# A change to a kernel

A Trainium2 kernel in Tile. Each change is traced through the code before it is run; then its result is given, and at the end why.

## The inputs

From the reference program:

~~~python
D_MODEL = 1024
BATCH = 1
SEQ = 512
DEPTH = 1
DEC_BATCH = 1
DEC_SEQ = 1024
PAST_LEN = 128
EPS = 1e-6
CHUNK = 64
CONV_K = 5
D_FF = 4 * D_MODEL
GLA_HEADS = 4
GLA_DK = D_MODEL // 16
GLA_DV = D_MODEL // 8
GLA_RANK = 16
GLA_NORMALIZER = 16.0
GDN_HEADS = 4
GDN_DH = D_MODEL // 8
SSD_DINNER = D_MODEL
SSD_HEADDIM = 64
SSD_HEADS = SSD_DINNER // SSD_HEADDIM
SSD_GROUPS = 2
SSD_HPG = SSD_HEADS // SSD_GROUPS
SSD_DSTATE = 64
GLA_QK = GLA_HEADS * GLA_DK
GLA_V = GLA_HEADS * GLA_DV
GDN_W = GDN_HEADS * GDN_DH
SSD_CONV_CH = SSD_DINNER + 2 * SSD_GROUPS * SSD_DSTATE
D_MIX = GLA_V + GDN_W + SSD_DINNER
IN_SPLITS = (GLA_QK, GLA_QK, GLA_V, GLA_V, 2 * GLA_RANK,
             3 * GDN_W, GDN_W, 2 * GDN_HEADS, 2 * GDN_HEADS,
             SSD_DINNER, SSD_CONV_CH, 2 * SSD_HEADS)
D_IN_PROJ = 2 * GLA_QK + 2 * GLA_V + 2 * GLA_RANK + 4 * GDN_W + 4 * GDN_HEADS + SSD_DINNER + SSD_CONV_CH + 2 * SSD_HEADS
kernel_name = "hymba_style_bidir_gla_gdn_ssd_encoder"
~~~

The reference program's inputs, by name, type and shape:

~~~text
x_prompt: float32 [1, 512, 1024]
x_sample: float32 [1, 1024, 1024]
norm_mix_w: float32 [1, 1024]
w_in: float32 [1, 1024, 5968]
gla_gk_up: float32 [1, 2, 16, 256]
gla_gk_bias: float32 [1, 2, 256]
gla_norm_w: float32 [1, 128]
gdn_conv_w: float32 [1, 5, 1536]
gdn_A_log: float32 [1, 2, 4]
gdn_dt_bias: float32 [1, 2, 4]
gdn_norm_w: float32 [1, 128]
ssd_conv_w: float32 [1, 5, 1280]
ssd_conv_b: float32 [1, 1280]
ssd_A_log: float32 [1, 2, 16]
ssd_dt_bias: float32 [1, 2, 16]
ssd_D: float32 [1, 16]
ssd_norm_w: float32 [1, 1024]
w_out: float32 [1, 2048, 1024]
norm_mlp_w: float32 [1, 1024]
w_up: float32 [1, 1024, 4096]
w_down: float32 [1, 4096, 1024]
norm_f_w: float32 [1024]
~~~

## The kernel

This version passes the check below. Parts that the changes do not touch are left out, as marked.

~~~python
import math
import heapq
from contextlib import ExitStack, contextmanager
import concourse.bass as bass
import concourse.tile as tile
from concourse import mybir
from concourse._compat import with_exitstack
F32 = mybir.dt.float32
F32R = mybir.dt.float32r
AF = mybir.ActivationFunctionType
ALU = mybir.AluOpType
PSUM = bass.MemoryType.PSUM
DRAM = bass.MemoryType.DRAM
P = 128
D = 1024
KT = 8
EPS = 1e-6
NEG = -1.0e30
LEAD = 47
WHOLE, HALVES = (slice(0, 512),), (slice(0, 256), slice(256, 512))
XN = 5
G_SMALL = 0
G_GDN = 1
G_SB, G_SC = 17, 18
G_SSD = 19
G_GLA = 35
NG = 47
C_NMIX, C_NMLP, C_NF = 0, 8, 16
C_GTAP = 24
C_STAP = 84
C_SBIAS = 134
C_GLAN, C_GDNN = 144, 145
C_SSDN, C_SSDD = 146, 154
C_GBIAS, C_ALOG, C_SGN, C_MDT, C_KEEP = 162, 163, 164, 165, 166
C_UPB = 167
NPK = 171
class Buf:
    def __init__(self, name, shape, dtype, ring=None, real=None, track=True):
        self.name, self.shape, self.dtype, self.ring, self.real, self.track = name, tuple(shape), dtype, ring, real, track
        self.acc = []
        self.slot = self.last = None
        self.left = 0
class V:
    def __init__(self, buf, off, ap, box, dmap, dtype):
        self.buf, self.off, self.ap, self.box, self.dmap, self.dtype = buf, off, tuple(ap), tuple(box), dmap, dtype
    @staticmethod
    def of(buf):
        ap, st = [], 1
        for n in reversed(buf.shape):
            ap.append((st, n))
            st *= n
        nd = len(buf.shape)
        return V(buf, 0, reversed(ap), [(0, n) for n in buf.shape], tuple(range(nd)), buf.dtype)
    @property
    def shape(self):
        return tuple(n for _, n in self.ap)
    def __getitem__(self, idx):
# ... lines 58 to 60 left out
        for i, (st, n) in enumerate(self.ap):
            x = idx[i] if i < len(idx) else slice(None)
            d = self.dmap[i]
            if isinstance(x, int):
# ... lines 65 to 82 left out
    def rearrange(self, pat, **sz):
        lhs, rhs = (self._parse(x) for x in pat.split("->"))
        one = {}
        assert len(lhs) == len(self.ap)
        for g, (st, n), d in zip(lhs, self.ap, self.dmap):
            known = math.prod(sz[k] for k in g if k in sz)
            for k in g:
                if k not in sz:
                    sz[k] = n // known
            cur = st * n if st else 0
            for k in g:
                cur = cur // sz[k] if st else 0
                one[k] = (cur, sz[k], d if len(g) == 1 else None)
        ap, dm = [], []
        for g in rhs:
            st, n, d = one[g[-1]]
            for k in reversed(g[:-1]):
                s2, n2, _ = one[k]
                assert n2 == 1 or s2 == st * n or n == 1, pat
                if n == 1:
                    st = s2
                n *= n2
            ap.append((st, n))
            dm.append(d if len(g) == 1 else None)
        return V(self.buf, self.off, ap, self.box, tuple(dm), self.dtype)
# ... lines 108 to 121 left out
    def to_broadcast(self, shape):
        ap = [(0, m) if n == 1 and m != 1 else (st, n) for (st, n), m in zip(self.ap, shape)]
        assert tuple(n for _, n in ap) == tuple(shape)
        return V(self.buf, self.off, ap, self.box, (None,) * len(ap), self.dtype)
    def bitcast(self, dt):
        return V(self.buf, self.off, self.ap, self.box, self.dmap, dt)
    def free(self):
        return math.prod(n for _, n in self.ap[1:])
    def real(self):
        r = bass.AP(tensor=self.buf.real.tensor, offset=self.off, ap=[list(x) for x in self.ap])
        return r if self.dtype == self.buf.dtype else r.bitcast(self.dtype)
# ... lines 133 to 136 left out
    def __init__(self, name, width, n, side, space=None, more=0, after=None, look=0):
        self.name, self.width, self.n, self.side, self.space, self.more, self.after, self.look = (
            name, width, n, side, space, more, after, look)
        self.base = n
        self.order = []
        self.next = 0
        self.slots = None
        self.blocked = []
TABLES = {AF.Tanh: ("exp_and_others",), AF.Exp: ("exp_and_others", "natural_log_exp_and_others"),
          AF.Ln: ("natural_log",), "Ln+Exp": ("natural_log_exp_and_others", "natural_log")}
class Rec:
    def __init__(self):
        self.ops, self.lane, self.rings, self.uid, self.shift = [], "dense", {}, 0, 0
    def ring(self, name, width, n, side="left", **kw):
        self.rings[name] = Ring(name, width, n, side, **kw)
    def tile(self, ring, shape, dtype=F32, name="t"):
        self.uid += 1
        r = self.rings[ring]
        assert math.prod(shape[1:]) <= r.width, (name, shape)
        b = Buf(f"{name}_{self.uid}", shape, dtype, r)
        r.order.append(b)
        return V.of(b)
    def engine(self, name):
        return Eng(self, name)
class Eng:
    def __init__(self, rec, name):
        self._rec, self._name = rec, name
# ... lines 164 to 202 left out
    def _covers(v):
        return math.prod(n for _, n in v.ap) == math.prod(h - l for l, h in v.box)
# ... lines 205 to 231 left out
def ports(o):
    vs = [x for x in list(o.args) + list(o.kw.values()) if isinstance(x, V)]
    ins = [v for v in vs[1:] if v.free() > 1 and not (v.buf.ring is not None and v.buf.ring.space is not None)]
    return len(ins) > (0 if o.eng == "gpsimd" else 1)
LAT = {
# ... lines 237 to 242 left out
SLOT = {"tensor": 200.0, "scalar": 160.0, "vector": 140.0, "gpsimd": 85.0, "sync": 950.0}
DMAISS, DMAGO, DMABW = 475.0, 650.0, 360.0
SLACK = 100.0
TABLE = 1283.0
PATIENCE = 6000.0
GAIN = 1000.0
PORTS = 0.45
URGENT, LOADS = 70, 400
SMALL, SHARE = 600.0, 1.5
AHEAD = dict(dense=500, sample=500, mix=100000)
def schedule(rec):
# ... lines 254 to 289 left out
    table = [None]
    small = [0.0]
    order = []
    def switch(o):
        return o.act is not None and table[0] not in o.act
# ... lines 295 to 324 left out
    def push(e, i):
        heapq.heappush(hot[e][ops[i].lane == "mix"], (ops[i].key, i))
    def pop(e):
        dense, mix = hot[e]
        if dense and mix:
            o = ops[dense[0][1]]
            f = fronts[o.lane]
            if e == "tensor":
                first = dense if small[0] > SMALL else mix
            else:
                first = mix if f and o.pos > f[-1].pos + (LOADS if e == "sync" else URGENT) else dense
        else:
            first = dense or mix
        return heapq.heappop(first)[1]
    def enable(o):
        f = fronts[o.lane]
        if o.eng != "tensor" and f and o.pos > f[-1].pos + AHEAD[o.lane] and any(
                b.ring is not None and b.slot is None for b in o.bufs.values()):
            heapq.heappush(early[o.lane], (o.pos, o.idx))
            return
        t = slots(o)
        if t is not None:
            for e in o.flex or (o.eng,):
                if e not in o.queued:
                    o.queued.add(e)
                    heapq.heappush(cold[e], (max(t, o.ready), o.idx))
    def unblock(r):
        w, r.blocked = [o for o in r.blocked if not o.done], []
        for o in w:
            if any(b.ring is r and b.slot is None and b.pos > r.next + r.look + 2 for b in o.bufs.values()):
                r.blocked.append(o)
            else:
                o.stuck = False
                enable(o)
# ... lines 359 to 363 left out
    while n < len(ops):
# ... lines 365 to 444 left out
        if e == "tensor":
            small[0] = max(0.0, small[0] + (SHARE * c if c < 150.0 else -c))
        order.append(o)
        o.done = True
# ... lines 449 to 480 left out
def replay(tc, rec, order, pools):
    nc = tc.nc
    def conv(x):
        return x.real() if isinstance(x, V) else x
    with tc.manual_schedule():
        for o in order:
            for b in o.new:
                b.real = pools(b).tile(list(b.shape), b.dtype, tag=f"{b.ring.name}{b.slot}", name=b.name, bufs=1)
            if o.load:
                nc.scalar.preload_act_table_set(o.load)
            getattr(getattr(nc, o.eng), o.meth)(*[conv(x) for x in o.args], **{k: conv(x) for k, x in o.kw.items()})
@with_exitstack
def kernel_body(ctx, tc, xp_t, xs_t, w_in, w_out, w_up, w_down, par, up, out_p, out_s):
    rec = Rec()
    PE, DVE, ACT, POOL, SP, ANY = (
        rec.engine(x) for x in ("tensor", "vector", "scalar", "gpsimd", "sync", "either"))
    cp = ctx.enter_context(tc.tile_pool(name="cp", bufs=1))
    dp = ctx.enter_context(tc.tile_pool(name="dp", bufs=1, space=DRAM))
# ... lines 499 to 508 left out
    def const(shape, name):
        return V.of(Buf(name, shape, F32, real=cp.tile(list(shape), F32, name=name)))
    def dram(shape, name):
        return V.of(Buf(name, shape, F32, real=dp.tile(list(shape), F32, name=name)))
    def ext(ap):
        return V.of(Buf(ap.tensor.name, ap.shape, F32, real=ap, track=False))
    xp_t, xs_t, w_in, w_out, w_up, w_down, par, up, out_p, out_s = (
        ext(x) for x in (xp_t, xs_t, w_in, w_out, w_up, w_down, par, up, out_p, out_s))
    page = lambda shape, name: rec.tile("p", shape, F32, name)
    small = lambda shape, name: rec.tile("s", shape, F32, name)
    psm = lambda shape, name: rec.tile("m", shape, F32, name)
    psd = lambda name: rec.tile("d", [P, 512], F32, name)
    tmp = lambda name: rec.tile("e", [P, 512], F32, name)
    @contextmanager
    def lane(x):
        old, rec.lane = rec.lane, x
        yield
        rec.lane = old
    @contextmanager
    def shifted(n):
        rec.shift += n
        yield
        rec.shift -= n
    def mm(o, l, r, start=True, stop=True, **kw):
        PE.matmul(o, l, r, start=start, stop=stop, **kw)
    def act(o, i, f, **kw):
        ACT.activation(o, i, f, **kw)
    def copy(o, i, **kw):
        ACT.activation(o, i, AF.Copy, **kw)
    def tt(e, o, a, b, op):
        e.tensor_tensor(o, a, b, op=op)
    MUL, ADD, SUB = ALU.mult, ALU.add, ALU.subtract
    def stt(o, a, sc, b, op0, op1):
        DVE.scalar_tensor_tensor(o, a, sc, b, op0=op0, op1=op1)
    def bc(ap, shape):
        return ap.to_broadcast(shape)
    ident = const([P, P], "ident")
    POOL.memset(ident, 0.0)
    POOL.affine_select(ident, ident, pattern=[[-1, P]], compare_op=ALU.not_equal, fill=1.0, base=0,
                       channel_multiplier=1)
    ones = const([P, P], "ones")
    DVE.memset(ones, 1.0)
    onesr = V.of(Buf("onesr", (P, P), F32R, real=cp.tile([P, P], F32R, name="onesr")))
    copy(onesr, ones)
    pk = const([P, NPK], "pk")
    SP.dma_start(pk, par)
# ... lines 555 to 573 left out
    def mkseq(name, x, out, n):
        s = Seq()
        s.name, s.x, s.out, s.n = name, x, out, n
        s.C, s.nb = n // P, n // 512
        s.raw = [dram([P, n], f"raw_{name}_{g}") for g in range(NG)]
        s.mix = [dram([P, n], f"mix_{name}_{g}") for g in range(16)]
# ... lines 580 to 582 left out
        s.shr = [dram([P, s.C, 2, P], f"shr_{name}_{h}") for h in range(4)]
        s.pkd = [[dram([P, s.C, 4, P], f"pkd_{name}_{h}_{d}") for d in range(2)] for h in range(4)]
        s.nd = [[dram([P, s.C, P], f"nd_{name}_{h}_{d}") for d in range(2)] for h in range(4)]
        s.zt = [dram([2, s.C, 4, 32, 32], f"zt_{name}_{h}") for h in range(4)]
        s.xt = [dram([2, s.C, 4, 32, 32], f"xt_{name}_{h}") for h in range(4)]
        s.et = const([P, 4, 2, s.C], f"et_{name}")
        s.colt = const([P, s.C, 4, 24], f"col_{name}")
# ... lines 590 to 592 left out
    def piece(src):
        w = rec.tile("w", [P, 2, 512], F32R, "w")
        split(src, w, ANY)
        return w
    def wtile(src, nk=KT):
        st = rec.tile("wst", [P, nk * P], F32, "wst")
        SP.dma_start(st, src)
        return [piece(st[:, k:k + 512]) for k in range(0, nk * P, 512)]
    def split(src, hl, e):
        copy(hl[:, 0, :], src)
        tt(e, hl[:, 1, :], src, hl[:, 0, :].bitcast(F32), SUB)
    def colsum(ps, src, *parts):
        copy(parts[0], src)
        tt(ANY, parts[1], src, parts[0].bitcast(F32), SUB)
        for i in range(2):
            mm(ps, onesr, parts[i], i == 0, i == 1)
    def colsum_page(ps, src):
        colsum(ps, src, *(rec.tile("p", [P, 512], F32R, "cs") for _ in range(2)))
    def unit(ps, w, hs, nk=KT):
        n = 0
        for k in range(nk):
            a, b = (w[k // 4][:, i, k % 4 * P:(k % 4 + 1) * P] for i in range(2))
            hh, hl = hs[k][:, 0, :], hs[k][:, 1, :]
            for l, r in ((a, hh), (a, hl), (b, hh)):
                mm(ps, l, r, n == 0, n == 3 * nk - 1)
                n += 1
    def rsq(ps, dst, scale, b=None, room=None):
        act(dst, ps, AF.Ln, bias=eps, scale=scale, tables="Ln+Exp")
        act(dst, dst, AF.Exp, scale=-0.5, bias=(b if b is not None else 0.0))
        if room is not None:
            stt(room, dst, -0.5 * scale, dst, MUL, MUL)
            stt(room, ps, EPS / scale, room, ADD, MUL)
            stt(dst, room, 1.5, dst, ADD, MUL)
    def rms(src, sums=((DVE, (0, 1, 2, 3, 4, 5, 6)), (DVE, (7,))), n=512):
# ... lines 627 to 636 left out
        ps = psd("nps")[:, 0:n]
        mm(ps, ones, acc[0], True, False)
        mm(ps, ones, acc[1], False, True)
        rsq(ps, acc[0], 1.0 / D, room=acc[1])
        return acc[0]
    def norm_split(src, wcol, r=None):
        out = []
        for k in range(KT):
            h = tmp("nh")
            if r is None:
                DVE.tensor_scalar(h, src(k), col(wcol + k), None, op0=MUL)
            else:
                stt(h, src(k), col(wcol + k), r, MUL, MUL)
            hl = rec.tile("q4", [P, 2, 512], F32R, "h")
            split(h, hl, ANY)
            out.append(hl)
        return out
    def load(s, b, between=None):
        xt = []
        for k2 in range(4):
            x = rec.tile("q4", [P, 2, 512], F32, "xt")
            SP.dma_start(x, s.x[2 * k2:2 * k2 + 2, :, b * 512:(b + 1) * 512].rearrange("k p t -> p k t"))
            xt.append(x)
            if k2 == 0 and between:
                between()
        return lambda k: xt[k // 2][:, k % 2, :]
    def in_proj(p, s):
        n, rp, rs = [0], [], []
        def half():
            n[0] += 1
            return rec.tile("x" if n[0] <= XN else "q4", [P, 2, 512], F32R, "h")
        def features_prompt():
            x, h = [], []
            for k2 in range(4):
                x.append(rec.tile("q4", [P, 2, 512], F32, "xt"))
                SP.dma_start(x[k2], p.x[2 * k2:2 * k2 + 2].rearrange("k p t -> p k t"))
                for k in (2 * k2, 2 * k2 + 1):
                    hl, v = half(), x[k2][:, k % 2, :]
                    copy(hl[:, 0, :], v, scale=col(C_NMIX + k))
                    stt(hl[:, 1, :], v, col(C_NMIX + k), hl[:, 0, :].bitcast(F32), MUL, SUB)
                    h.append(hl)
            return x, h
        def sample_rms(b):
# ... lines 680 to 687 left out
            colsum(ps, acc, *(rec.tile("e", [P, 512], F32R, "cs") for _ in range(2)))
# ... lines 689 to 691 left out
        def features_sample(b):
            h = []
            r = sample_rms(b)
            for k in range(KT):
                v = tmp("xs")
                SP.dma_start(v, s.x[k, :, b * 512:(b + 1) * 512])
                stt(v, v, col(C_NMIX + k), r, MUL, MUL)
                hl = half()
                split(v, hl, ANY)
                h.append(hl)
            return h
        def out(q, g, b, w, h):
            ps = psd("ip")
            unit(ps, w, h)
            v = tmp("ev")
            if q is p:
                tt(DVE, v, ps, rp[0], MUL)
            else:
                copy(v, ps)
            SP.dma_start(q.raw[g][:, b * 512:(b + 1) * 512], v)
        w = wtile(w_in[0])
        x, hp = features_prompt()
        hs = []
        for g in range(LEAD):
# ... lines 716 to 720 left out
            if g == 0:
                rs.append(rec.tile("q4", [P, 2, 512], F32, "rb"))
# ... lines 723 to 729 left out
    def gates(s, b):
        sl = slice(b * 512, (b + 1) * 512)
        p = page([P, 512], "gp")
        SP.dma_start(p, s.raw[G_SMALL][:, sl])
        bs = slice(4 * b, 4 * b + 4)
        keep = page([64, 4, P], "keep")
        POOL.memset(keep, 1.0)
# ... lines 737 to 745 left out
        DVE.tensor_scalar(u, e, 1.0, None, op0=ADD)
# ... lines 747 to 752 left out
        tt(DVE, l, l, u, SUB)
        stt(l, y, 0.0, l, ALU.max, ADD)
        g = e
        DVE.tensor_scalar(g, l, coef[0:64, :], None, op0=MUL)
        DVE.tensor_scalar(l, l, 1.0e-18, None, op0=ALU.max)
        act(l, l, AF.Ln, tables="Ln+Exp")
        DVE.tensor_scalar(l, l, pk[0:64, C_MDT:C_MDT + 1], None, op0=MUL)
        cum = page([64, 4, P], "cum")
        fl = lambda t: t.rearrange("p c t -> p (c t)")
        kf, cf = fl(keep), fl(cum)
        DVE.tensor_tensor_scan(cf[0:32, :], kf[0:32, :], g[0:32, :], 0.0, op0=MUL, op1=ADD)
        DVE.tensor_tensor_scan(cf[32:64, ::-1], kf[32:64, ::-1], g[32:64, ::-1], 0.0, op0=MUL, op1=ADD)
        SP.dma_start(s.cumd[:, sl], cf)
        qa = page([P, 4, P], "qa")
        l3 = l.rearrange("p (c t) -> p c t", t=P)
        tt(DVE, qa[0:64], l3, cum, SUB)
        tt(DVE, l3[0:32], qa[0:32], bc(cum[0:32, :, P - 1:P], [32, 4, P]), ADD)
        tt(DVE, l3[32:64], qa[32:64], bc(cum[32:64, :, 0:1], [32, 4, P]), ADD)
        DVE.tensor_scalar(l, l, 80.0, None, op0=ALU.min)
        act(qa[64:128], l3, AF.Exp)
        pt = psm([P, 4, P], "pt")
        for c in range(4):
            PE.transpose(pt[:, c, :], qa[:, c, :], ident)
        copy(s.colt[:, bs], pt.rearrange("p c (g x) -> p c g x", x=32)[:, :, :, 0:24])
        for d in range(2):
            act(s.ecol[:, bs, d, :], s.colt[:, bs, d, 16:24], AF.Exp, scale=-1.0)
        DVE.tensor_scalar(s.neg[:, bs], s.ecol[:, bs, :, 0:4], -1.0, None, op0=MUL)
        ut = page([P, 512], "upt")
        for j in range(2):
            SP.dma_start(ut[64 + 32 * j:96 + 32 * j, :], up)
        for h in range(4):
            if h % 2 == 0:
                pus = [psm([P, 512], "up") for _ in range(2)]
                for j in range(2):
                    r = slice(64 + 32 * j, 96 + 32 * j)
                    mm(pus[j], ut[r, (h + j) * P:(h + j + 1) * P], p[r, :])
            pu = pus[h % 2]
            a = page([P, 512], "la")
            act(a, pu, AF.Abs, bias=col(C_UPB + h))
            act(a, a, AF.Exp, scale=-1.0)
            act(a, a, AF.Ln, bias=1.0, tables="Ln+Exp")
            v = page([P, 512], "lv")
            DVE.tensor_scalar(v, pu, col(C_UPB + h), 0.0, op0=ADD, op1=ALU.min)
            tt(DVE, v, v, a, SUB)
            SP.dma_start(s.lsd[h][:, sl], v)
    def conv(s, g, b, tap, bias):
        x = page([P, 516], "cx")
        lo, hi = 512 * b - 2, 512 * b + 514
        a, z = max(lo, 0), min(hi, s.n)
        if a > lo:
            POOL.memset(x[:, 0:a - lo], 0.0)
        if z < hi:
            POOL.memset(x[:, z - lo:516], 0.0)
        SP.dma_start(x[:, a - lo:z - lo], s.raw[g][:, a:z])
        y = page([P, 512], "cy")
        act(y, x[:, 0:512], AF.Identity, scale=tap(0), bias=(bias if bias is not None else zero))
        for i in range(1, 5):
            stt(y, x[:, i:i + 512], tap(i), y, MUL, ADD)
        t = x[:, 0:512]
        act(t, y, AF.Tanh)
        stt(y, t, 1.0, y, ADD, MUL)
        return y
    def rows(dst, s, r, b):
        src = s.cumd[r:r + 1, b * 512:(b + 1) * 512]
        SP.dma_start(dst, bc(src.rearrange("(o r) t -> o r t", o=1), [dst.shape[0], 1, 512]).rearrange("p r t -> p (r t)"))
    def mask(ap, d, fill):
        sg = 1 if d == 0 else -1
        POOL.affine_select(ap, ap, pattern=[[0, 4], [sg, P]], compare_op=ALU.is_ge, fill=fill, base=0,
                           channel_multiplier=-sg)
    def transp(f):
        pt = psm([P, 4, P], "tp")
        for c in range(4):
            PE.transpose(pt[:, c, :], f[:, c * P:(c + 1) * P], ident)
        return pt
    def to_tok(f, name="tok"):
        pt = transp(f)
        t = page([P, 4, P], name)
        copy(t, pt)
        return t
    def silu2(z):
        t = page([P, 512], "sz")
        act(t, z, AF.Tanh, scale=0.5)
        stt(z, t, 1.0, z, ADD, MUL)
    def head_out(s, b, o, gg, wcol, kt):
        sl = slice(b * 512, (b + 1) * 512)
        sq = page([P, 512], "hs")
        act(sq, o, AF.Square)
        ps = psm([P, 512], "hps")
        colsum_page(ps, sq)
        rsq(ps, sq, 1.0 / P)
        tt(DVE, sq, o, sq, MUL)
        gt = page([P, 512], "hg")
        SP.dma_start(gt, s.raw[gg][:, sl])
        silu2(gt)
        stt(gt, sq, wcol, gt, MUL, MUL)
        SP.dma_start(s.mix[kt][:, sl], gt)
    def states(s, dec, nh, dS):
        C = s.C
        m = P * C
        POOL.memset(dec[0:64, :, C - 1:C], 0.0)
        POOL.memset(dec[64:128, :, 0:1], 0.0)
        w = P // nh
        d0 = rec.tile("q", [P, nh, w, C], F32, "d0")
        copy(d0, bc(dec.rearrange("p h (o c) -> p h o c", o=1), [P, nh, w, C]))
        POOL.memset(dS[0:64, :, C - 1:C], 0.0)
        POOL.memset(dS[64:128, :, 0:1], 0.0)
        Sx = rec.tile("q", [P, P, C], F32, "Sx")
        POOL.memset(Sx[0:64, 0, 0:1], 0.0)
        POOL.memset(Sx[64:128, P - 1, C - 1:C], 0.0)
        f0 = d0.rearrange("p h x c -> p (h x c)")
        f1, fx = dS.rearrange("p x c -> p (x c)"), Sx.rearrange("p x c -> p (x c)")
        DVE.tensor_tensor_scan(fx[0:64, 1:m], f0[0:64, 0:m - 1], f1[0:64, 0:m - 1], 0.0, op0=MUL, op1=ADD)
        DVE.tensor_tensor_scan(fx[64:128, m - 2::-1], f0[64:128, m - 1:0:-1], f1[64:128, m - 1:0:-1], 0.0,
                               op0=MUL, op1=ADD)
        return Sx
    def gdn_pre(s, h, b):
        g0 = G_GDN + 4 * h
        sl = slice(b * 512, (b + 1) * 512)
        bs = slice(4 * b, 4 * b + 4)
        vf = conv(s, g0 + 2, b, lambda i: gtap(8 + h, i), None)
        vt = to_tok(vf)
        SP.dma_start(s.shr[h][:, bs, 1, :], vt)
        kf = conv(s, g0 + 1, b, lambda i: gtap(4 + h, i), None)
        qf = conv(s, g0, b, lambda i: gtap(h, i), None)
        for f, b_ in ((kf, None), (qf, lnq)):
            sq = page([P, 512], "l2")
            act(sq, f, AF.Square)
            ps = psm([P, 512], "l2p")
            colsum_page(ps, sq)
            rsq(ps, sq, 1.0, b_)
            tt(DVE, f, f, sq, MUL)
        SP.dma_start(s.shr[h][:, bs, 0, :], kf.rearrange("p (c t) -> p c t", t=P))
        kt = transp(kf)
        for d in range(2):
            kd = page([P, 4, P], "kd")
            wc = 64 + d * 32 + 16 + h
            tt(DVE, kd, kt, bc(s.colt[:, bs, wc // 32, wc % 32:wc % 32 + 1], [P, 4, P]), MUL)
            SP.dma_start(s.pkd[h][d][:, bs, 3, :], kd)
        L, N, A = [], [], []
        for d in range(2):
            R = page([P, 4, P], "R")
            rows(R.rearrange("p c t -> p (c t)"), s, d * 32 + 16 + h, b)
            e = page([P, 4, P], "eR")
            act(e, R, AF.Exp)
            POOL.tensor_copy(s.et[:, h, d, bs], e[:, :, (P - 1) * (1 - d)])
            tt(POOL, e, qf.rearrange("p (c t) -> p c t", t=P), e, MUL)
            SP.dma_start(s.pkd[h][d][:, bs, 2, :], e)
            mask(R, d, NEG)
            for c in range(4):
                cx = d * 32 + 16 + h
                act(R[:, c, :], R[:, c, :], AF.Exp, bias=s.colt[:, 4 * b + c, cx // 32, cx % 32:cx % 32 + 1])
            L.append(R)
            N.append(page([P, 4, P], "N"))
            A.append(page([P, 4, P], "A"))
        for c2 in range(2):
            ps = psm([P, 2, 2, P], "kk")
            for c in range(2):
                t0 = (2 * c2 + c) * P
                mm(ps[:, c, 0, :], kf[:, t0:t0 + P], kf[:, t0:t0 + P])
                mm(ps[:, c, 1, :], kf[:, t0:t0 + P], qf[:, t0:t0 + P])
            ls = slice(2 * c2, 2 * c2 + 2)
            for d in range(2):
                for c in range(2):
                    cl = 2 * c2 + c
                    stt(N[d][:, cl, :], ps[:, c, 0, :], s.ecol[:, 4 * b + cl, d, 4 + h:5 + h], L[d][:, cl, :], MUL, MUL)
                tt(DVE, A[d][:, ls, :], ps[:, :, 1, :], L[d][:, ls, :], MUL)
        for d in range(2):
            SP.dma_start(s.nd[h][d][:, bs, :], N[d])
            SP.dma_start(s.pkd[h][d][:, bs, 0, :], A[d])
            Dg = small([P, 4, 32], "Dg")
            for q in range(4):
                qs = slice(32 * q, 32 * q + 32)
                copy(Dg[qs], N[d][qs, :, qs])
            if d == 1:
                Dt = small([P, 4, 32], "Dt")
                DVE.transpose(Dt.rearrange("p c x -> p (c x)"), Dg.rearrange("p c x -> p (c x)"))
                Dg = Dt
            SP.dma_start(s.zt[h][d, bs].rearrange("c q r x -> (q r) c x"), Dg)
    def gdn_inv(s, hs):
        ni = 8 * s.C
        m = ni * len(hs)
        Z = rec.tile("q", [m, 32, 32], F32, "Z")
        X = rec.tile("q", [m, 32, 32], F32, "X")
        T = page([m, 256], "T")
        for i, h in enumerate(hs):
            SP.dma_start(Z[i * ni:(i + 1) * ni], s.zt[h].rearrange("d c q r x -> (d c q) r x"))
        POOL.memset(X, 0.0)
        POOL.memset(X.rearrange("p r x -> p (r x)")[:, ::33], 1.0)
        for r in range(31, 0, -1):
            w = 32 - r
            t3 = T[:, :r * w].rearrange("p (a b) -> p a b", b=w)
            tt(DVE, t3, bc(Z[:, 0:r, r:r + 1], [m, r, w]), bc(X[:, r:r + 1, r:], [m, r, w]), MUL)
            tt(DVE, X[:, 0:r, r:], X[:, 0:r, r:], t3, SUB)
        for i, h in enumerate(hs):
            SP.dma_start(s.xt[h].rearrange("d c q r x -> (d c q) r x"), X[i * ni:(i + 1) * ni])
    def gdn_merge(s, h, d, b):
        bs = slice(4 * b, 4 * b + 4)
        N = page([P, 4, P], "Nm")
        SP.dma_start(N, s.nd[h][d][:, bs])
        I0 = small([P, 4, 32], "I0")
        SP.dma_start(I0, s.xt[h][d, bs].rearrange("c q r x -> (q r) c x"))
        I1 = small([P, 4, 32], "I1")
        DVE.transpose(I1.rearrange("p c x -> p (c x)"), I0.rearrange("p c x -> p (c x)"))
        Yb, Yt = (I0, I1) if d == 0 else (I1, I0)
        t = page([P, 4, P], "TT")
        POOL.memset(t, 0.0)
        q32 = lambda q: slice(32 * q, 32 * q + 32)
        for q in range(4):
            copy(t[q32(q), :, q32(q)], Yb[q32(q)])
        pairs = ((0, 1), (2, 3)) if d == 0 else ((1, 0), (3, 2))
        ha, hb = (0, 1) if d == 0 else (1, 0)
        p12 = psm([P, 4, 4, 32], "q12")
        p1, p2 = p12[:, 0], p12[:, 1]
        for c in range(4):
            for x, y in pairs:
                mm(p1[q32(y), c, :], N[q32(x), c, q32(y)], Yt[q32(x), c, :], tile_position=(32 * x, 32 * y))
        q1 = small([P, 4, 32], "q1")
        for x, y in pairs:
            copy(q1[q32(y)], p1[q32(y)])
        p2 = psm([P, 4, 32], "q2")
        for c in range(4):
            for x, y in pairs:
                mm(p2[q32(x), c, :], q1[q32(y), c, :], Yb[q32(y), c, :], tile_position=(32 * y, 32 * x))
                mm(p2[q32(y), c, :], Yb[q32(y), c, :], q1[q32(y), c, :], tile_position=(32 * y, 32 * y))
        yt = page([P, 4, 64], "yt")
        x, y = pairs[ha]
        xa, xb = slice(32 * (x % 2), 32 * (x % 2) + 32), slice(32 * (y % 2), 32 * (y % 2) + 32)
        POOL.memset(yt[q32(x), :, xb], 0.0)
        copy(yt[q32(x), :, xa], Yt[q32(x)])
        copy(yt[q32(y), :, xb], Yt[q32(y)])
        DVE.tensor_scalar(yt[q32(y), :, xa], p2[q32(y)], -1.0, None, op0=MUL)
        for x, y in pairs:
            DVE.tensor_scalar(t[q32(x), :, q32(y)], p2[q32(x)], -1.0, None, op0=MUL)
        sa, sb = slice(64 * ha, 64 * ha + 64), slice(64 * hb, 64 * hb + 64)
        p3 = psm([P, 4, 64], "q3")
        for c in range(4):
            mm(p3[sb, c, :], N[sa, c, sb], yt[sa, c, :])
        q3 = page([P, 4, 64], "q3")
        copy(q3[sb], p3[sb])
        p4 = psm([P, 4, 64], "q4")
        for c in range(4):
            mm(p4[sa, c, :], q3[sb, c, :], t[sb, c, sb])
        DVE.tensor_scalar(t[sa, :, sb], p4[sa], -1.0, None, op0=MUL)
        SP.dma_start(s.pkd[h][d][:, bs, 1, :], t)
    def gdn_chain(s, hs):
        C = s.C
        o = {(h, b): page([P, 4, P], "o") for h in hs for b in range(s.nb)}
        S = {}
        for st in range(C):
            last = st == C - 1
            W = []
            for h in hs:
                for d in range(2):
                    c = st if d == 0 else C - 1 - st
                    pk_ = page([P, 4, P], "pk")
                    SP.dma_start(pk_, s.pkd[h][d][:, c])
                    sh = page([P, 2, P], "sh")
                    SP.dma_start(sh, s.shr[h][:, c])
                    W.append((h, d, c, [pk_[:, i, :] for i in range(4)], sh[:, 0, :], sh[:, 1, :]))
            rr, U = {}, {}
            for h, d, c, pk_, kf, vtok in W:
                rr[h, d] = vtok
                if st:
                    p1 = psm([P, P], "ks")
                    mm(p1, kf, S[h, d])
                    rr[h, d] = small([P, P], "r")
                    stt(rr[h, d], p1, s.neg[:, c, d, h:h + 1], vtok, MUL, ADD)
            for h, d, c, (A, TT, QD, kd), kf, vtok in W:
                p2 = psm([P, P], "tr")
                mm(p2, TT, rr[h, d])
                U[h, d] = small([P, P], "U")
                copy(U[h, d], p2, scale=s.ecol[:, c, d, 4 + h:5 + h])
            for h, d, c, (A, TT, QD, kd), kf, vtok in W:
                Sd = S.get((h, d))
                p3 = psm([P, P], "o")
                if st:
                    mm(p3, Sd, QD, True, False)
                if not last:
                    p4 = psm([P, P], "ds")
                    mm(p4, kd, U[h, d])
                    Sn = small([P, P], "S")
                    if st:
                        stt(Sn, Sd, s.et[:, h, d, c:c + 1], p4, MUL, ADD)
                    else:
                        DVE.tensor_copy(Sn, p4)
                    S[h, d] = Sn
                mm(p3, U[h, d], A, st == 0, True)
                oc = o[h, c // 4][:, c % 4, :]
                if st < C // 2:
                    copy(oc, p3)
                else:
                    tt(DVE, oc, oc, p3, ADD)
        for h in hs:
            for b in range(s.nb):
                head_out(s, b, o[h, b].rearrange("p c t -> p (c t)"), G_GDN + 4 * h + 3, hn[:, 1:2], 4 + h)
    def gdn_heads(s, hs):
        for h in hs:
            for b in range(s.nb):
                gdn_pre(s, h, b)
    def gdn_solve(s, hs):
        gdn_inv(s, hs)
        for h in hs:
            for d in range(2):
                for b in range(s.nb):
                    gdn_merge(s, h, d, b)
    def ssd(s):
        blk = range(s.nb)
        Bf = [conv(s, G_SB, b, lambda i: stap(8, i), sbias(8)) for b in blk]
        Cf = [conv(s, G_SC, b, lambda i: stap(9, i), sbias(9)) for b in blk]
        Btok = [to_tok(Bf[b]) for b in blk]
        pc = []
        for b in blk:
            pc.append([psm([P, 4, P], "cbp") for _ in range(2)])
            for c in range(4):
                cs = slice(c * P, (c + 1) * P)
                for g in range(2):
                    gs = slice(64 * g, 64 * g + 64)
                    mm(pc[b][g][:, c, :], Bf[b][gs, cs], Cf[b][gs, cs])
            for g in range(2):
                cbt = page([P, 4, P], "cb")
                copy(cbt, pc[b][g])
                pc[b][g] = cbt
        for g in range(2):
            gs = slice(64 * g, 64 * g + 64)
            Cd, cb, acc = [], [], []
            for b in blk:
                cd = page([P, 512], "Cd")
                for hf in range(2):
                    copy(cd[64 * hf:64 * hf + 64, :], Cf[b][gs, :])
                Cd.append(cd)
                cb.append(pc[b][g])
                acc.append(page([P, 512], "acc"))
            for t in range(4 * g, 4 * g + 4):
                ssd_tile(s, g, t, Btok, Cd, cb, acc)
            for b in blk:
                ps = psm([P, 512], "gps")
                colsum_page(ps, acc[b])
                rsq(ps, acc[b], 1.0 / 2048)
                SP.dma_start(s.rbs[g][:, b * 512:(b + 1) * 512], acc[b])
    def ssd_tile(s, g, t, Btok, Cd, cb, acc):
        C = s.C
        blk = range(s.nb)
        xf = [conv(s, G_SSD + 2 * t, b, lambda i: stap(t, i), sbias(t)) for b in blk]
        xtok = [to_tok(xf[b]) for b in blk]
        dS = rec.tile("q", [P, 2, 64, C], F32, "dS")
        dec = small([P, 2, C], "dec")
        Cx = {}
        for b in blk:
            ps = psm([P, 2, 2, 2, 64], "ds")
            Xw = [page([P, 2, 2, 2, 64], "Xw") for _ in range(2)]
            for hh in range(2):
                x = page([P, 4, P], "Cx")
                for d in range(2):
                    rows(x[64 * d:64 * d + 64].rearrange("p c t -> p (c t)"), s, d * 32 + 2 * t + hh, b)
                act(x, x, AF.Exp)
                POOL.tensor_copy(dec[0:64, hh, 4 * b:4 * b + 4], x[0:64, :, P - 1])
                POOL.tensor_copy(dec[64:128, hh, 4 * b:4 * b + 4], x[64:128, :, 0])
                tt(DVE, x, x, Cd[b].rearrange("p (c t) -> p c t", t=P), MUL)
                Cx[b, hh] = x
            for c2 in range(2):
                for d in range(2):
                    w0 = 64 + d * 32 + 2 * t
                    cs = slice(4 * b + 2 * c2, 4 * b + 2 * c2 + 2)
                    w = s.colt[:, cs, w0 // 32, w0 % 32:w0 % 32 + 2].rearrange("p c (h o) -> p c h o", o=1)
                    tt(POOL if d else DVE, Xw[c2][:, :, :, d, :],
                       xtok[b][:, 2 * c2:2 * c2 + 2].rearrange("p c (h x) -> p c h x", x=64), bc(w, [P, 2, 2, 64]), MUL)
                for j in range(2):
                    mm(ps[64 * j:64 * j + 64, c2].rearrange("p h d x -> p (h d x)"), Btok[b][:, 2 * c2 + j, 64 * g:64 * g + 64],
                       Xw[c2][:, j].rearrange("p h d x -> p (h d x)"))
            for j in range(2):
                for d in range(2):
                    copy(dS[64 * d:64 * d + 64, :, :, 4 * b + j:4 * b + 4:2].rearrange("p h x c -> p c h x"),
                         ps[64 * j:64 * j + 64, :, :, d, :])
        Sx = states(s, dec, 2, dS.rearrange("p h x c -> p (h x) c"))
        for b in blk:
            sl = slice(b * 512, (b + 1) * 512)
            ps = psm([P, 4, P], "y")
            eb = []
            for hh in range(2):
                E = []
                for d in range(2):
                    R = page([P, 4, P], "E")
                    cx = d * 32 + 2 * t + hh
                    rows(R.rearrange("p c t -> p (c t)"), s, cx, b)
                    mask(R, d, NEG)
                    for c in range(4):
                        act(R[:, c, :], R[:, c, :], AF.Exp, bias=s.colt[:, 4 * b + c, cx // 32, cx % 32:cx % 32 + 1])
                    E.append(R)
                tt(DVE, E[0], E[0], E[1], ADD)
                tt(DVE, E[0], E[0], cb[b], MUL)
                eb.append(E[0])
            for c in range(4):
                for first in (True, False):
                    for hh in range(2):
                        hs = slice(64 * hh, 64 * hh + 64)
                        if first:
                            mm(ps[hs, c, :], Sx[:, hs, 4 * b + c], Cx[b, hh][:, c, :], True, False)
                        else:
                            mm(ps[hs, c, :], xtok[b][:, c, hs], eb[hh][:, c, :], False, True)
            z = page([P, 512], "z")
            SP.dma_start(z, s.raw[G_SSD + 2 * t + 1][:, sl])
            y = page([P, 512], "y")
            stt(y, xf[b], col(C_SSDD + t), ps.rearrange("p c t -> p (c t)"), MUL, ADD)
            silu2(z)
            tt(DVE, z, z, y, MUL)
            SP.dma_start(s.mix[8 + t][:, sl], z)
            if t % 4 == 0:
                act(acc[b], z, AF.Square)
            else:
                act(y, z, AF.Square)
                tt(DVE, acc[b], acc[b], y, ADD)
    def gla_head(s, h):
        C = s.C
        blk = range(s.nb)
        g0 = G_GLA + 6 * (h // 2)
        hr = 64 * (h % 2)
        mid, tot, ko = (small([P, C], x) for x in ("mid", "tot", "ko"))
        qd, kd, vtok = [], [], []
        dS = rec.tile("q", [P, P, C], F32, "dS")
        keepg = page([P, 4, P], "keepg")
        POOL.memset(keepg, 1.0)
        POOL.memset(keepg[0:64, :, 0:1], 0.0)
        POOL.memset(keepg[64:128, :, P - 1:P], 0.0)
        for b in blk:
            sl = slice(b * 512, (b + 1) * 512)
            bs = slice(4 * b, 4 * b + 4)
            vf = page([P, 512], "vf")
            SP.dma_start(vf, s.raw[g0 + 2 + 2 * (h % 2)][:, sl])
            vtok.append(to_tok(vf))
            q, k, g, G = (page([P, 4, P], x) for x in ("q", "k", "g", "G"))
            fl = lambda t: t.rearrange("p c t -> p (c t)")
            SP.dma_start(fl(g), s.lsd[h][:, sl])
            for hf in range(2):
                hs = slice(64 * hf, 64 * hf + 64)
                SP.dma_start(fl(q)[hs], s.raw[g0][hr:hr + 64, sl])
                SP.dma_start(fl(k)[hs], s.raw[g0 + 1][hr:hr + 64, sl])
            kf, gf, Gf = fl(keepg), fl(g), fl(G)
            DVE.tensor_tensor_scan(Gf[0:64, :], kf[0:64, :], gf[0:64, :], 0.0, op0=MUL, op1=ADD)
            DVE.tensor_tensor_scan(Gf[64:128, ::-1], kf[64:128, ::-1], gf[64:128, ::-1], 0.0, op0=MUL, op1=ADD)
            POOL.tensor_copy(mid[0:64, bs], G[0:64, :, 63])
            POOL.tensor_copy(mid[64:128, bs], G[64:128, :, 64])
            POOL.tensor_copy(tot[0:64, bs], G[0:64, :, P - 1])
            POOL.tensor_copy(tot[64:128, bs], G[64:128, :, 0])
            tt(DVE, G, G, bc(mid[:, bs].rearrange("p (c o) -> p c o", o=1), [P, 4, P]), SUB)
            tt(DVE, ko[:, bs], tot[:, bs], mid[:, bs], SUB)
            sc = 1.0 / 16.0
            for x in (ko, mid, tot):
                act(x[:, bs], x[:, bs], AF.Exp, scale=sc)
            act(g, G, AF.Exp, scale=sc)
            act(G, G, AF.Exp, scale=-sc)
            stt(q, g, 0.125, q, MUL, MUL)
            tt(DVE, k, G, k, MUL)
            qd.append(q)
            kd.append(k)
            ktok = to_tok(fl(k))
            ps = psm([P, 4, P], "ds")
            for c in range(4):
                mm(ps[:, c, :], ktok[:, c, :], vtok[b][:, c, :])
            tt(DVE, dS[:, :, bs].rearrange("p x c -> p c x"), ps,
               bc(ko[:, bs].rearrange("p (c o) -> p c o", o=1), [P, 4, P]), MUL)
        Sx = states(s, tot.rearrange("p (h c) -> p h c", h=1), 1, dS)
        tt(DVE, Sx, Sx, bc(mid.rearrange("p (o c) -> p o c", o=1), [P, P, C]), MUL)
        for b in blk:
            pa = [psm([P, 4, P], "at") for _ in range(2)]
            for c in range(4):
                for d in range(2):
                    dh = slice(64 * d, 64 * d + 64)
                    mm(pa[d][:, c, :], kd[b][dh, c, :], qd[b][dh, c, :])
            at = []
            for d in range(2):
                a = page([P, 4, P], "at")
                copy(a, pa[d])
                mask(a, d, 0.0)
                at.append(a)
            tt(DVE, at[0], at[0], at[1], ADD)
            ps = psm([P, 4, P], "o")
            for c in range(4):
                mm(ps[:, c, :], vtok[b][:, c, :], at[0][:, c, :], True, False)
                mm(ps[:, c, :], Sx[:, :, 4 * b + c], qd[b][:, c, :], False, True)
            copy(at[1], ps)
            head_out(s, b, at[1].rearrange("p c t -> p (c t)"), g0 + 3 + 2 * (h % 2), hn[:, 0:1], h)
    def tail(s):
        blk = range(s.nb)
        sl = lambda b: slice(b * 512, (b + 1) * 512)
        x2 = [[rec.tile("q4", [P, 2, 512], F32, "x2") for _ in range(4)] for _ in blk]
        xk = lambda b, k: x2[b][k // 2][:, k % 2, :]
        for hf in range(2):
            rbs, hh = [], []
            for b in blk:
                if hf:
                    rbs.append(rec.tile("q4", [P, 2, 512], F32, "rb"))
                    for g in range(2):
                        SP.dma_start(rbs[b][:, g, :], s.rbs[g][:, sl(b)])
                hh.append([])
                for k in range(KT):
                    f = tmp("mf")
                    SP.dma_start(f, s.mix[hf * 8 + k][:, sl(b)])
                    if hf:
                        stt(f, f, hn[:, 2 + k:3 + k], rbs[b][:, k // 4, :], MUL, MUL)
                    m = rec.tile("q4", [P, 2, 512], F32R, "m")
# ... lines 1253 to 1267 left out
        for fb in range(8):
            acts = [[] for _ in blk]
            for f in range(4):
                w = wtile(w_up[4 * fb + f])
                for b in blk:
# ... lines 1273 to 1276 left out
                    a = rec.tile("q4", [P, 2, 512], F32R, "a")
# ... lines 1278 to 1299 left out
    def relu2(r, z, rr):
        stt(r, z, 0.0, rr, ALU.max, MUL)
        act(r, r, AF.Square)
    sp_ = mkseq("p", xp_t, out_p, 512)
    ss_ = mkseq("s", xs_t, out_s, 1024)
    def mixers(s):
        for b in range(s.nb):
            gates(s, b)
        per = 2 if s.nb == 2 else 4
        for h0 in range(0, 4, per):
            gdn_heads(s, range(h0, h0 + per))
            gdn_solve(s, range(h0, h0 + per))
        for h0 in (0, 2):
            gdn_chain(s, (h0, h0 + 1))
        ssd(s)
        for h in range(4):
            gla_head(s, h)
# ... lines 1317 to 1323 left out
    order, _ = schedule(rec)
    left = ctx.enter_context(tc.tile_pool(name="left", bufs=1))
    psum = ctx.enter_context(tc.tile_pool(name="psum", bufs=1, space=PSUM))
    late = [ExitStack() for _ in range(2)]
    right = {}
    def opened(x, close=()):
        if x not in right:
            for i in close:
                late[i].close()
            right[x] = (ctx if x == "rest" else late[x != "mix"]).enter_context(
                tc.tile_pool(name=x, bufs=1, side="right", reuse_waits="tile"))
        return right[x]
    opened("mix")
    opened("features")
    def pools(b):
        r = b.ring
        if r.space is not None:
            return psum
        if r.name == "x":
            return right["features"]
        if b.slot >= r.base:
            return opened("more", (1,)) if r.side == "right" else opened("rest", (1, 0))
        return left if r.side == "left" else right["mix"]
    replay(tc, rec, order, pools)
def _layout(a):
# ... lines 1349 to 1354 left out
    z = lambda n: np.zeros((1024, n), f)
    small = []
    for d in range(2):
        small += [cols(o_dt + 16 * d, 16), cols(o_aa + 4 * d, 4), cols(o_be + 4 * d, 4), z(8)]
    small += [cols(o_lr, 32)] * 2
    gs = [np.concatenate(small, axis=1)]
    for h in range(4):
        gs += [cols(o_qkv + j * 512 + 128 * h) for j in range(3)] + [cols(o_dg + 128 * h)]
# ... lines 1363 to 1397 left out
    for h in range(4):
        for d in range(2):
            par[64 * d:64 * d + 64, C_UPB + h] = a["gla_gk_bias"][0, d, 64 * h:64 * h + 64]
            up[16 * d:16 * d + 16, 128 * h + 64 * d:128 * h + 64 * d + 64] = a["gla_gk_up"][0, d, :, 64 * h:64 * h + 64]
    xt = lambda x: np.ascontiguousarray(x[0].T).reshape(8, 128, -1)
    arrs = dict(xp_t=xt(a["x_prompt"]), xs_t=xt(a["x_sample"]), w_in=w_in, w_out=wo, w_up=wu, w_down=wd,
                par=par, up=up)
    return {k: np.ascontiguousarray(v) for k, v in arrs.items()}
def kernel(**inputs):
# ... lines 1407 to 1413 left out
    for name, a in _layout({k: _np.asarray(v) for k, v in inputs.items()}).items():
        arrays[f"in_{name}_dram"] = a
        args.append(nc.dram_tensor(f"in_{name}_dram", a.shape, _mybir.dt.from_np(a.dtype), kind="ExternalInput").ap())
    for i, n in enumerate((512, 1024)):
        args.append(nc.dram_tensor(f"out_{i}_dram", (8, 128, n), F32, kind="ExternalOutput").ap())
# ... lines 1419 to 1424 left out
~~~

## The check

Each version is built for the chip and then run in the instruction-level simulator with its race detector on. The run must end, and the outputs must be finite and agree with the reference within bounds. A version can fail by a data race, a semaphore race, a deadlock, NaN or inf, wrong values, a read of memory that it has not written, or a refusal by the build. The simulator fills memory that was never written with NaN and refuses most reads of bytes that still belong to an earlier tile. Tile gives a tile its slot at its first write; tiles of one tag take their slots in the order in which the code first writes them, while other ready work may be reordered; a deadlock over slots is found when the kernel is built.

## Change 1, to the kernel above

~~~diff
--- before.py
+++ after.py
@@ -945,55 +945,63 @@
             tt(DVE, X[:, 0:r, r:], X[:, 0:r, r:], t3, SUB)
         for i, h in enumerate(hs):
             SP.dma_start(s.xt[h].rearrange("d c q r x -> (d c q) r x"), X[i * ni:(i + 1) * ni])
-    def gdn_merge(s, h, d, b):
+    def gdn_merge(s, h, b):
         bs = slice(4 * b, 4 * b + 4)
-        N = page([P, 4, P], "Nm")
-        SP.dma_start(N, s.nd[h][d][:, bs])
-        I0 = small([P, 4, 32], "I0")
-        SP.dma_start(I0, s.xt[h][d, bs].rearrange("c q r x -> (q r) c x"))
-        I1 = small([P, 4, 32], "I1")
-        DVE.transpose(I1.rearrange("p c x -> p (c x)"), I0.rearrange("p c x -> p (c x)"))
-        Yb, Yt = (I0, I1) if d == 0 else (I1, I0)
-        t = page([P, 4, P], "TT")
-        POOL.memset(t, 0.0)
         q32 = lambda q: slice(32 * q, 32 * q + 32)
-        for q in range(4):
-            copy(t[q32(q), :, q32(q)], Yb[q32(q)])
-        pairs = ((0, 1), (2, 3)) if d == 0 else ((1, 0), (3, 2))
-        ha, hb = (0, 1) if d == 0 else (1, 0)
-        p12 = psm([P, 4, 4, 32], "q12")
-        p1, p2 = p12[:, 0], p12[:, 1]
+        N, Yb, Yt, t = [], [], [], []
+        for d in range(2):
+            N.append(page([P, 4, P], "Nm"))
+            SP.dma_start(N[d], s.nd[h][d][:, bs])
+            I0 = small([P, 4, 32], "I0")
+            SP.dma_start(I0, s.xt[h][d, bs].rearrange("c q r x -> (q r) c x"))
+            I1 = small([P, 4, 32], "I1")
+            DVE.transpose(I1.rearrange("p c x -> p (c x)"), I0.rearrange("p c x -> p (c x)"))
+            Yb.append(I1 if d else I0)
+            Yt.append(I0 if d else I1)
+            t.append(page([P, 4, P], "TT"))
+            POOL.memset(t[d], 0.0)
+            for q in range(4):
+                copy(t[d][q32(q), :, q32(q)], Yb[d][q32(q)])
+        pairs = (((0, 1), (2, 3)), ((1, 0), (3, 2)))
+        each = [(d, x, y) for i in range(2) for d in range(2) for x, y in pairs[d][i:i + 1]]
+        p1 = psm([P, 4, 32], "q1")
         for c in range(4):
-            for x, y in pairs:
-                mm(p1[q32(y), c, :], N[q32(x), c, q32(y)], Yt[q32(x), c, :], tile_position=(32 * x, 32 * y))
+            for d, x, y in each:
+                mm(p1[q32(y), c, :], N[d][q32(x), c, q32(y)], Yt[d][q32(x), c, :], tile_position=(32 * x, 32 * y))
         q1 = small([P, 4, 32], "q1")
-        for x, y in pairs:
-            copy(q1[q32(y)], p1[q32(y)])
-        p2 = psm([P, 4, 32], "q2")
+        copy(q1, p1)
+        p2 = [psm([P, 4, 32], "q2") for _ in range(2)]
         for c in range(4):
-            for x, y in pairs:
-                mm(p2[q32(x), c, :], q1[q32(y), c, :], Yb[q32(y), c, :], tile_position=(32 * y, 32 * x))
-                mm(p2[q32(y), c, :], Yb[q32(y), c, :], q1[q32(y), c, :], tile_position=(32 * y, 32 * y))
+            for d, x, y in each:
+                mm(p2[d][q32(x), c, :], q1[q32(y), c, :], Yb[d][q32(y), c, :], tile_position=(32 * y, 32 * x))
+                mm(p2[d][q32(y), c, :], Yb[d][q32(y), c, :], q1[q32(y), c, :], tile_position=(32 * y, 32 * y))
+        half = lambda d: (slice(64 * d, 64 * d + 64), slice(64 - 64 * d, 128 - 64 * d))
         yt = page([P, 4, 64], "yt")
-        x, y = pairs[ha]
-        xa, xb = slice(32 * (x % 2), 32 * (x % 2) + 32), slice(32 * (y % 2), 32 * (y % 2) + 32)
-        POOL.memset(yt[q32(x), :, xb], 0.0)
-        copy(yt[q32(x), :, xa], Yt[q32(x)])
-        copy(yt[q32(y), :, xb], Yt[q32(y)])
-        DVE.tensor_scalar(yt[q32(y), :, xa], p2[q32(y)], -1.0, None, op0=MUL)
-        for x, y in pairs:
-            DVE.tensor_scalar(t[q32(x), :, q32(y)], p2[q32(x)], -1.0, None, op0=MUL)
-        sa, sb = slice(64 * ha, 64 * ha + 64), slice(64 * hb, 64 * hb + 64)
+        for d in range(2):
+            x, y = pairs[d][d]
+            xa, xb = slice(32 * (x % 2), 32 * (x % 2) + 32), slice(32 * (y % 2), 32 * (y % 2) + 32)
+            POOL.memset(yt[q32(x), :, xb], 0.0)
+            copy(yt[q32(x), :, xa], Yt[d][q32(x)])
+            copy(yt[q32(y), :, xb], Yt[d][q32(y)])
+            DVE.tensor_scalar(yt[q32(y), :, xa], p2[d][q32(y)], -1.0, None, op0=MUL)
+            for x, y in pairs[d]:
+                DVE.tensor_scalar(t[d][q32(x), :, q32(y)], p2[d][q32(x)], -1.0, None, op0=MUL)
         p3 = psm([P, 4, 64], "q3")
         for c in range(4):
-            mm(p3[sb, c, :], N[sa, c, sb], yt[sa, c, :])
+            for d in range(2):
+                sa, sb = half(d)
+                mm(p3[sb, c, :], N[d][sa, c, sb], yt[sa, c, :])
         q3 = page([P, 4, 64], "q3")
-        copy(q3[sb], p3[sb])
+        copy(q3, p3)
         p4 = psm([P, 4, 64], "q4")
         for c in range(4):
-            mm(p4[sa, c, :], q3[sb, c, :], t[sb, c, sb])
-        DVE.tensor_scalar(t[sa, :, sb], p4[sa], -1.0, None, op0=MUL)
-        SP.dma_start(s.pkd[h][d][:, bs, 1, :], t)
+            for d in range(2):
+                sa, sb = half(d)
+                mm(p4[sa, c, :], q3[sb, c, :], t[d][sb, c, sb])
+        for d in range(2):
+            sa, sb = half(d)
+            DVE.tensor_scalar(t[d][sa, :, sb], p4[sa], -1.0, None, op0=MUL)
+            SP.dma_start(s.pkd[h][d][:, bs, 1, :], t[d])
     def gdn_chain(s, hs):
         C = s.C
         o = {(h, b): page([P, 4, P], "o") for h in hs for b in range(s.nb)}
@@ -1052,9 +1060,8 @@
     def gdn_solve(s, hs):
         gdn_inv(s, hs)
         for h in hs:
-            for d in range(2):
-                for b in range(s.nb):
-                    gdn_merge(s, h, d, b)
+            for b in range(s.nb):
+                gdn_merge(s, h, b)
     def ssd(s):
         blk = range(s.nb)
         Bf = [conv(s, G_SB, b, lambda i: stap(8, i), sbias(8)) for b in blk]
~~~

### Trace

1. The diff, hunk by hunk.
- Hunk 1, loads: `gdn_merge` loses `d`; `N`, `I0`, `I1`, `t` are made for both directions in one call (rings "p" and "s").
- Hunk 1, first product: `p12` becomes one PSUM tile `p1` [P,4,32] written by four pairs in `each`; `copy(q1, p1)` is now whole.
- Hunk 1, second product: `p2` becomes two PSUM tiles, one per `d`.
- Hunk 1, `yt`: one page filled by both directions.
- Hunk 1, `p3`, `q3`, `p4`: one tile each, halves written per `d`; `copy(q3, p3)` is whole.
- Hunk 2: `gdn_solve` drops the `d` loop.

2. Values of `each`. i=0 gives (0,0,1), (1,1,0); i=1 gives (0,2,3), (1,3,2). The order is (d,x,y) = (0,0,1), (1,1,0), (0,2,3), (1,3,2).

3. Coverage of `p1`. Outputs `p1[q32(y), c, :]` land in quadrants 1, 0, 3, 2 for each c = 0..3. All 128 partitions and all 4×32 columns are written before `copy(q1, p1)`, so the whole copy reads nothing unwritten. `q1[q32(y)]` belongs to one direction per quadrant: d=0 owns 1 and 3, d=1 owns 0 and 2. The second product reads `q1[q32(y), c, :]` with the same (d,y), which matches. Every matmul has start=True and stop=True, so clearing the bits of a neighbour loses no partial sum.

4. Does `p1` take a row-tile conflict? The Trainium skill, PSUM — Partial Sum Buffer, states that different row tiles may not write one bank together, and measures the error for one bank × quadrant. The tile is 128 fp32 = 512 B per partition, one bank. Row and column per matmul: (0→q1), (32→q0), (64→q3), (96→q2). Across c the same quadrant always gets the same row tile: q1 from row 0, q0 from row 32, q3 from row 64, q2 from row 96. No bank × quadrant sees two row tiles within this tile. The bank as a whole sees four row tiles where it saw two before; under the per-quadrant form of the rule the count is irrelevant, and under a per-bank form two row tiles would already have been a conflict in the version that passes.

5. `p2`. For d=0: y=1, x=0 writes q0 and q1 from row 32; y=3, x=2 writes q2 and q3 from row 96. For d=1: y=0, x=1 writes q1 and q0 from row 0; y=2, x=3 writes q3 and q2 from row 64. A single tile would have put rows 32 and 0 into q0 of one bank; `p2 = [psm([P, 4, 32], "q2") for _ in range(2)]` gives two tiles that are live together, hence two banks. Each is fully written, one row tile per quadrant.

6. `yt`. d=0: `pairs[0][0]` = (0,1), the old `pairs[ha]` with ha=0. xa=0:32, xb=32:64. Partitions 0:32 get zero in xb and `Yt[0]` in xa; partitions 32:64 get `Yt[0]` in xb and −p2 in xa. d=1: `pairs[1][1]` = (3,2), the old ha=1. x%2=1 gives xa=32:64, y%2=0 gives xb=0:32; partitions 96:128 and 64:96 are filled the same way. The halves 0:64 and 64:128 are disjoint and each fully written. The inner `for x, y in pairs[d]` rebinds x, y only after their last use, and the next trip sets them afresh.

7. `half(d)`. d=0: (0:64, 64:128). d=1: (64:128, 0:64). The old sa, sb were (64·ha, 64·hb) with (0,1) and (1,0): identical. `yt[sa]` for d=0 is 0:64 and for d=1 is 64:128, the halves filled in step 6.

8. `p3`. d=0 reads operands at partitions 0:64 (row 0) and writes 64:128; d=1 reads 64:128 (row 64) and writes 0:64. One bank (256 fp32 = 1 KiB), two row tiles, back to back, but quadrants 2,3 always come from row 0 and quadrants 0,1 always from row 64, for c = 0 to 3. Both halves are written, so `copy(q3, p3)` is covered. `lhsT` and `rhs` start at the same partition in each matmul, as the tile position demands. This is the first place where 64-row tiles of different rows share a bank; the quadrants stay disjoint, which is the condition of step 4.

9. `p4`. d=0: `q3[64:128]`, `t[0][64:128, c, 64:128]` into `p4[0:64]`. d=1: `q3[0:64]`, `t[1][0:64, c, 0:64]` into `p4[64:128]`. `q3[sb]` is the direction's own result of step 8. `t[d][sb, :, sb]` was zeroed by the memset, given diagonals, and given the off-diagonal block in step 6 before this read. The evacuations read `p4[0:64]` and `p4[64:128]`, both on DVE, so no second reader engine is added. The d=0 read could be placed while d=1 matmuls are pending; those target other quadrants, and Tile serialises same-bank pairs of two engines in a tensor anyway.

10. Neighbours across PSUM tiles. A bank reused by a later tile waits for the release of the earlier one. `p1` is read by ACT only, `p2[d]` by DVE only, `p3` by ACT only. The last readers precede reuse, so different row tiles of successive tiles in one slot are separated by a read.

11. Slots. Live at peak per call: pages N×2, t×2, yt, q3 = 6 (before 4); smalls I0×2, I1×2, q1 = 5 (before 3); PSUM "m" at most two `p2` plus a neighbour. Can PSUM ring order block? Ring order is p1, p2[0], p2[1], p3, p4. `p1` frees after `copy(q1, p1)`, which needs no later tile; both `p2` free after DVE writes into `yt` and `t`, needing only the page `yt`. Two slots suffice, and `gdn_chain` and `ssd` already hold two or more "m" tiles at once (`p3` with `p4`, `pc[b]`). `gdn_chain` holds 4 `o` plus 8 operand pages for nb=2, and 4 `S` with `rr` and `U` smalls, above 6 and 5. First writes follow creation order in each ring: N0, t0, N1, t1, yt, q3; I0, I1, I0, I1, q1; p2[0] at (0,0,1) before p2[1]. The ring sizes and `slots` are left out; ring width is unchanged, so no space is added.

12. DRAM. `s.nd[h][d]` comes from `gdn_pre` and `s.xt[h]` from `gdn_inv`, both recorded earlier; `s.pkd[h][d][:, bs, 1, :]` is still written for every h, d, b before `gdn_chain`. The dependency tracking lines are left out, but the access forms are the same expressions as before with `d` looped inside.

13. Weighing. Arithmetic per direction is unchanged, whole-tile copies read only written bytes, and slot demand stays under existing peaks. The riskiest new access is different row tiles writing one bank in `mm(p3[sb, c, :], N[d][sa, c, sb], yt[sa, c, :])` and likewise `p1` and `p4`; `half(d)` keeps the output quadrants of `p3` and `p4` disjoint, `q32(y)` over `each` those of `p1`, and the one case that would have overlapped is split by the two-tile `p2` line. A stricter per-bank check remains a possible but lesser risk. The forecast is a pass.

Verdict before the run: it passes the check (chance of passing: 77 in 100).

### Result

The version passed the check.

## Why change 1 passed

A near version failed with a data race:

~~~text
PsumBankConflict: PSUM bank conflict (core 0): PE WRITE(q2_807_2881) and the earlier PE WRITE(q2_807_2881) both use PSUM bank 5, partitions 32-63, and nothing orders them: the earlier instruction is PE instruction #1068 and engine PE is only synchronized with PE instructions through #1048. PSUM collision: two Tensor Engine matmuls from different row tiles (stationary operands at SBUF partitions 32 and 0, tiling mode 32x32) write the same PSUM bank quadrant (partitions 32-63 and 32-63) without ordering. The PE array runs different row tiles of one tiling mode concurrently; on trn2 this is NRT error 1004 (PSUM_COLLISION) at 4 or more fp32 columns per matmul and silently wrong sums at 1-2 colum [cut]
~~~

From that version to this one:

~~~diff
--- before.py
+++ after.py
@@ -971,9 +971,9 @@
         q1 = small([P, 4, 32], "q1")
         copy(q1, p1)
-        p2 = psm([P, 2, 4, 32], "q2")
+        p2 = [psm([P, 4, 32], "q2") for _ in range(2)]
         for c in range(4):
             for d, x, y in each:
-                mm(p2[q32(x), d, c, :], q1[q32(y), c, :], Yb[d][q32(y), c, :], tile_position=(32 * y, 32 * x))
-                mm(p2[q32(y), d, c, :], Yb[d][q32(y), c, :], q1[q32(y), c, :], tile_position=(32 * y, 32 * y))
+                mm(p2[d][q32(x), c, :], q1[q32(y), c, :], Yb[d][q32(y), c, :], tile_position=(32 * y, 32 * x))
+                mm(p2[d][q32(y), c, :], Yb[d][q32(y), c, :], q1[q32(y), c, :], tile_position=(32 * y, 32 * y))
         half = lambda d: (slice(64 * d, 64 * d + 64), slice(64 - 64 * d, 128 - 64 * d))
         yt = page([P, 4, 64], "yt")
@@ -984,7 +984,7 @@
             copy(yt[q32(x), :, xa], Yt[d][q32(x)])
             copy(yt[q32(y), :, xb], Yt[d][q32(y)])
-            DVE.tensor_scalar(yt[q32(y), :, xa], p2[q32(y), d], -1.0, None, op0=MUL)
+            DVE.tensor_scalar(yt[q32(y), :, xa], p2[d][q32(y)], -1.0, None, op0=MUL)
             for x, y in pairs[d]:
-                DVE.tensor_scalar(t[d][q32(x), :, q32(y)], p2[q32(x), d], -1.0, None, op0=MUL)
+                DVE.tensor_scalar(t[d][q32(x), :, q32(y)], p2[d][q32(x)], -1.0, None, op0=MUL)
         p3 = psm([P, 4, 64], "q3")
         for c in range(4):
~~~

The second product in `gdn_merge` was the weak place. Its row tile is 32·y, and it writes quadrants x and y. Direction 0 writes quadrants 0 and 1 from row 32, and 2 and 3 from row 96. Direction 1 writes the same pairs from rows 0 and 64.

The near version's `p2 = psm([P, 2, 4, 32], "q2")` is 256 fp32 in one bank, and `d` separates only columns. The message's rule: two row tiles of one tiling mode must not write one bank quadrant unordered. It names partitions 32-63 and operands at 32 and 0. The pair is likely `mm(p2[q32(y), d, c, :], ...)` for (0,0,1) and `mm(p2[q32(x), d, c, :], ...)` for (1,1,0).

`p2 = [psm([P, 4, 32], "q2") for _ in range(2)]` gives each direction its own bank. The original kernel handled one direction per call, each with its own `p2`.

`p1`, `p3` and `p4` keep one row tile per quadrant. The Trainium skill, PSUM — Partial Sum Buffer, measures the error per bank × quadrant, as the message has it, but also quotes AWS that different row tiles cannot access the same bank at the same time, whatever the quadrant. Those three tiles share a bank across row tiles; on a chip that is not run.

The trace in hindsight. Step 5 decided it. It named quadrant 0 for a single tile; the message names quadrant 1, and both get rows 32 and 0.

Step 11 is false in one count: "Live at peak … = 6 (before 4)". `copy(q3, p3)` follows the `p3` matmuls, the last readers of `N` and `yt`, so the peak needed is 5 (before 3).

Steps 10 to 12 rested on left-out lines: `slots`, ring sizes and dependency tracking. The pass settles the slot doubt. It also settles the per-bank doubt of steps 4, 8 and 13, for the simulator only.

To carry over. When a change merges row-tiled matmuls of two loop trips into shared PSUM tiles, list row tile against output quadrant for each bank. A bank quadrant must not be written from two row tiles of one tiling mode without an ordering between the writes: separate tiles avoid that, separate columns of one bank do not help.
